# A change to a kernel

A Trainium2 kernel in Tile. Each change is traced through the code before it is run; then its result is given, and at the end why.

## The inputs

From the reference program:

~~~python
D_MODEL = 1024
BATCH = 1
SEQ = 128
DEPTH = 2
DEC_BATCH = 1
DEC_SEQ = 512
PAST_LEN = 128
GRID_W = 64
N_BRANCH = 4
BRANCH_W = 512
H_A = 8
N_A = 64
LORA_W = 64
LORA_A = 64
RWKV_GN_EPS = 64e-5
H_B = 8
NOPE = 64
ROPE = 32
VDIM = 64
Q_LORA = 256
KV_LORA = 128
ROPE_BASE = 10000.0
Q_BLOCK = 128
G_C = 4
CHUNK = 128
G_D = 4
NORM_EPS = 1e-6
IN_W = 5728
SHIFT_W = 1728
IN_SPLITS = (512, 1024, 1536, 1600, 1664, 1728, 2240, 2496, 2624, 2656, 3168, 3680, 4192, 4704, 5216)
kernel_name = 'hybrid_rwkv_mla_gmlp_fnet_diffusion_step'
~~~

The reference program's inputs, by name, type and shape:

~~~text
x_prompt: float32 [1, 128, 1024]
x_sample: float32 [1, 512, 1024]
state_rwkv_fwd: float32 [1, 2, 8, 64, 64]
state_rwkv_bwd: float32 [1, 2, 8, 64, 64]
cache_mla_ckv: float32 [1, 2, 128, 128]
cache_mla_krope: float32 [1, 2, 128, 32]
c: float32 [1, 1024]
c_ctx: float32 [1024]
norm_g: float32 [2, 1024]
w_ada: float32 [2, 1024, 3072]
b_ada: float32 [2, 3072]
w_in: float32 [2, 1024, 5728]
shift_mu: float32 [2, 1728]
rwkv_w0: float32 [2, 2, 512]
rwkv_w_up: float32 [2, 2, 64, 512]
rwkv_a0: float32 [2, 2, 512]
rwkv_a_up: float32 [2, 2, 64, 512]
rwkv_k_k: float32 [2, 512]
rwkv_k_a: float32 [2, 512]
rwkv_r_k: float32 [2, 8, 64]
rwkv_ln_g: float32 [2, 512]
rwkv_ln_b: float32 [2, 512]
mla_q_norm: float32 [2, 256]
mla_w_q_up: float32 [2, 256, 768]
mla_kv_norm: float32 [2, 128]
mla_w_kv_up: float32 [2, 128, 1024]
gmlp_ln_g: float32 [2, 512]
gmlp_ln_b: float32 [2, 512]
gmlp_w_s: float32 [2, 4, 128, 128]
gmlp_b_s: float32 [2, 4, 128]
w_branch: float32 [2, 4, 512, 1024]
w_merge: float32 [2, 1024, 4096]
b_merge: float32 [2, 4096]
w_out: float32 [2, 1024, 1024]
final_norm_g: float32 [1024]
~~~

## The kernel

This version passes the check below. Parts that the changes do not touch are left out, as marked.

~~~python
import math
from contextlib import ExitStack, contextmanager
import concourse.bass as bass
import concourse.tile as tile
from concourse import mybir
from concourse._compat import with_exitstack
F32 = mybir.dt.float32
F32R = mybir.dt.float32r
F16 = mybir.dt.float16
AF = mybir.ActivationFunctionType
ALU = mybir.AluOpType
PSUM = bass.MemoryType.PSUM
DRAM = bass.MemoryType.DRAM
AX = mybir.AxisListType
D = 1024
T = 640
TC = 128
TL = 512
# ... lines 19 to 24 stand in the diff
_o = 0
for _n, _c in (("ng", 8), ("bada", 48), ("mu", 14), ("kk", 4), ("ka", 4), ("rk", 4), ("lng", 4), ("lnb", 4),
               ("qn", 2), ("kvn", 1), ("bm", 32), ("wa0", 16)):
# ... lines 28 to 31 left out
C_BLK = 128
# ... lines 33 to 36 left out
C_SEL = C_I64 + 64
NC_ = C_SEL + 2
@with_exitstack
def trunk(ctx: ExitStack, tc: tile.TileContext, A: dict, O: dict, dbg: dict):
    nc = tc.nc
    mm = nc.tensor.matmul
    V, S_, G = nc.vector, nc.scalar, nc.gpsimd
    cst = ctx.enter_context(tc.tile_pool(name="cst", bufs=1))
    lay = ctx.enter_context(tc.tile_pool(name="lay", bufs=2))
    wp = ctx.enter_context(tc.tile_pool(name="wp", bufs=3))
    hp_ = ctx.enter_context(tc.tile_pool(name="hp", bufs=1))
    ev = ctx.enter_context(tc.tile_pool(name="ev", bufs=1))
    dr = ctx.enter_context(tc.tile_pool(name="dr", bufs=1, space=DRAM))
# ... lines 50 to 63 stand in the diff
        while True:
            try:
                next(g)
            except StopIteration as e:
                return e.value
    def mix(main, side, rate):
        owed = 0.0
        for _ in main:
            owed += rate
            while owed >= 1.0:
                next(side, None)
                owed -= 1.0
# ... lines 76 to 78 left out
    blk = con[:, C_BLK:C_BLK + 128]
# ... lines 80 to 82 left out
    i64 = con[:, C_I64:C_I64 + 64]
    sel = con[0:4, C_SEL:C_SEL + 2]
    ones = cst.tile([128, 128], F32, name="ones")
# ... lines 86 to 95 left out
    cond = cst.tile([128, 8, 2], F32, name="cond")
    nc.sync.dma_start(cond, A["cond"])
    cth = cst.tile([128, 8, 2], F32, name="cth")
# ... lines 99 to 104 stand in the diff
    def wload(src, n, leng=None):
        raw = wp.tile([128, 512], F32, tag="wr", name="wr", bufs=3)
        nc.sync.dma_start(raw[:, :n], src)
        hi = wp.tile([128, 512], F32R, tag="wh", name="wh", bufs=3)
        lo = wp.tile([128, 512], F32R, tag="wl", name="wl", bufs=3)
        split(hi[:, :n], lo[:, :n], raw[:, :n], leng)
        return hi, lo
    def dense(src, K, act, step=1):
        ps = dense_ps()
        ahi, alo = act
        for k0 in range(0, K, 4):
            hi, lo = wload(src[:, k0 * 128:(k0 + 4) * 128], 512)
            for k in range(k0, k0 + 4):
                c = slice((k - k0) * 128, (k - k0) * 128 + 128)
                for wt, at, stp in ((hi, ahi, 0), (hi, alo, 1), (lo, ahi, 2)):
                    for b in range(2):
                        mm(ps[:, b, :320], wt[:, c], at(k)[:, b * 320:b * 320 + 320],
                           start=(k == 0 and stp == 0), stop=(k == K - 1 and stp == 2))
                if (k + 1) % step == 0 and k + 1 < K:
                    yield
        return ps[:, :, :320]
    def v2(t):
        return t.rearrange("p (b n) -> p b n", b=2)
    def rsqrt(out, x, n=T):
        t = tmp(n)
        S_.activation(out, x, AF.Abs_reciprocal_sqrt)
# ... lines 131 to 144 stand in the diff
    def layer_params(l):
        vec = lay.tile([128, NV], F32, tag="vec", name="vec")
        nc.sync.dma_start(vec, A["vec"][l])
        def g(n):
# ... lines 149 to 187 stand in the diff
        h_hi = hp_.tile([128, 8, T], F32R, tag="hhi", name="hhi")
        h_lo = hp_.tile([128, 8, T], F32R, tag="hlo", name="hlo")
# ... lines 190 to 199 stand in the diff
            xr = tmp()
            V.tensor_mul(xr, xt[:, k, :], rstd)
            hf = tmp(tag="f")
            for sg, (t0, n, _) in enumerate(SEGS):
                S_.activation(h_hi[:, k, t0:t0 + n], xr[:, t0:t0 + n], AF.Identity,
                              bias=mod[:, k, sg:sg + 1], scale=s1[:, k, sg:sg + 1])
# ... lines 206 to 210 left out
        def win(c, step=1):
            return dense(A["w_in"][l, c], 8, H, step)
        def shifted(c, ps, out):
            z = tmp()
            S_.copy(v2(z), ps)
            s = tmp()
# ... lines 217 to 223 stand in the diff
            S_.activation(v2(th), ps, AF.Tanh, scale=0.5)
            V.scalar_tensor_tensor(v2(th), v2(th), 1.0, ps, op0=ALU.add, op1=ALU.mult)
            return th
        def to_spill(row, src):
            nc.sync.dma_start(spill[l][:, :, row, :].rearrange("c p t -> p c t"),
                              src.rearrange("p (c t) -> p c t", t=64))
        def put_o(n, kc, t):
            nc.sync.dma_start(odr[l][n, kc], t)
        def zget(i):
# ... lines 233 to 268 stand in the diff
                for c in range(4):
                    ps = yield from win(c0 + c)
                    if c0 in (25, 29):
                        z = tmp(tag="f")
                        S_.activation(v2(z), ps, AF.Gelu_apprx_tanh)
                    elif c0 == 37:
                        z = tmp(tag="f")
                        S_.copy(v2(z), ps)
                    else:
# ... lines 278 to 291 stand in the diff
                kr = xa[:, 6:8, :].rearrange("p a t -> p (a t)")[:, 0:768]
                nc.sync.dma_start(kr[64:96, T:768], A["ckrope"][l])
                S_.copy(kr[64:96, 0:TC], z[64:96, 0:TC])
# ... lines 295 to 304 left out
                def normed(cs, gain, n):
                    raw = xa[:, 4:6, :]
                    sq = tmp()
                    for i, c in enumerate(cs):
                        ps = yield from win(c)
                        S_.copy(v2(raw[:, i, :]), ps)
                        s2 = sq if i == 0 else tmp()
                        S_.activation(s2, raw[:, i, :], AF.Square)
# ... lines 313 to 321 stand in the diff
                        V.scalar_tensor_tensor(raw[:, i, :], raw[:, i, :], gain[:, i:i + 1], rs, op0=ALU.mult, op1=ALU.mult)
                    return raw
                ck = yield from normed((14,), p["kvn"], 128)
# ... lines 325 to 331 left out
                q = yield from normed((15, 16), p["qn"], 256)
                q_hi = ap_.tile([128, 2, T], F32R, name="qhi")
                q_lo = ap_.tile([128, 2, T], F32R, name="qlo")
# ... lines 335 to 342 stand in the diff
                        c_h, c_l = ck_hi[:, 128 * tt:128 * tt + 128], ck_lo[:, 128 * tt:128 * tt + 128]
                        mm(ps, c_h, wv_hi[:, 0:256], start=True, stop=False)
                        mm(ps, c_h, wv_lo[:, 0:256], start=False, stop=False)
                        mm(ps, c_l, wv_hi[:, 0:256], start=False, stop=True)
                        S_.copy(v_hi[:, tt, :], ps)
                        V.tensor_sub(v_lo[:, tt, :], ps, v_hi[:, tt, :].bitcast(F32))
                    return v_hi, v_lo
# ... lines 350 to 356 stand in the diff
                    for j in range(2):
                        src = ps[64 * j:64 * j + 64, :, :384]
                        dh = kt_hi[j][0:64, :].rearrange("p (b n) -> p b n", b=2)
                        S_.copy(dh, src)
# ... lines 361 to 367 stand in the diff
                            for i in range(2):
                                mm(ps[:, i, :320], a, b[:, k, i * 320:i * 320 + 320],
                                   start=(k == 0 and stp == 0), stop=(k == 1 and stp == 2))
# ... lines 371 to 378 left out
                    qh_hi = a2.tile([96, T], F32R, tag="qh", name="qhh")
                    qh_lo = a2.tile([96, T], F32R, tag="ql", name="qhl")
                    split(qh_hi, qh_lo, qf)
# ... lines 382 to 388 stand in the diff
                        for i in range(kn // hn):
                            mm(ps[:, i, :hn], a, kk_[:, k0 + i * hn:k0 + i * hn + hn], start=(stp == 0), stop=(stp == 2))
                    sv = ps[:, 0:kn // hn, :hn]
# ... lines 392 to 394 left out
                    pe = a2.tile([128, T], F32, tag="pe", name="pe", bufs=8) if b else a2.tile([128, TC], F32, tag="pc", name="pc")
                    S_.activation(pe[:, 0:kn].rearrange("p (b n) -> p b n", n=hn), sv, AF.Exp, bias=st[:, 1:2], scale=scale,
                                  accum_out=st[:, 2:3])
# ... lines 398 to 404 stand in the diff
                        src = pn[0][:, 0:128] if kt == 0 else pn[1 + b][:, 128 * (kt - 1):128 * kt]
                        nc.tensor.transpose(tp[:, 128 * b:128 * b + 128], src, ident)
                    ph = a2.tile([128, 512], F32R, tag="ph", name="ph")
                    pl = a2.tile([128, 512], F32R, tag="pl", name="pl")
                    w = 128 * n
                    S_.copy(ph[:, 0:w], tp[:, 0:w])
# ... lines 411 to 422 stand in the diff
                    if hd < 8:
# ... lines 424 to 444 stand in the diff
                    ps = yield from win(21 + c)
                    sg = silu2(ps)
# ... lines 447 to 453 stand in the diff
                def t1k(name, shape=(128, 4, 64), dt=F32):
                    return rw.tile(list(shape), dt, tag="t1", name=name, bufs=14)
                def t2k(name, shape):
                    return rw.tile([128] + list(shape), F32, tag="t2", name=name, bufs=8)
                def t05(name):
                    return rw.tile([128, 4, 64], F16, tag="th", name=name, bufs=6)
                def keep(name, shape, dt=F32):
                    return rw.tile([128] + list(shape), dt, tag="k" + name, name=name, bufs=3)
                def b3(ps):
                    return ps[:, 0:256].rearrange("p (a t) -> p a t", t=64)
                def bc(ap, n):
                    return ap[:, None, :].to_broadcast([128, n, ap.shape[-1]])
                def intra(seg, i, d):
                    t0, n, nch = SEGS[seg]
                    c0 = t0 // 64
                    ch = c0 + (i if d == 0 else nch - 1 - i)
                    first = i < nch // 2
                    rk = rw.tile([128, 16, 64], F32, tag="rk", name="rk", bufs=3)
                    nc.sync.dma_start(rk, spill[l][ch])
# ... lines 473 to 491 stand in the diff
                    V.tensor_scalar(lw, thw.rearrange("p a t -> p (a t)"), -0.5 * DECAY, -0.5 * DECAY, op0=ALU.mult, op1=ALU.add)
                    Lc = t1k("Lc", (128, 256))
                    V.tensor_tensor_scan(Lc, smask, lw, 0.0, op0=ALU.mult, op1=ALU.add)
# ... lines 495 to 501 left out
                    PC = keep("PC", (4,))
                    G.tensor_copy(PC, P[:, :, 64])
                    Pi, Pe = P[:, :, 1:65], P[:, :, 0:64]
# ... lines 505 to 517 stand in the diff
                    V.tensor_mul(Ks[:, :, 1, :], kt, IP)
                    V.scalar_tensor_tensor(IP, tha, 1.0, IP, op0=ALU.add, op1=ALU.mult)
                    V.tensor_mul(Ks[:, :, 0, :], IP, inp(3))
# ... lines 521 to 528 left out
                    for hp in range(4):
                        mm(ps[64:128, 128 * hp:128 * hp + 128], vb[:, hp, :], ident, start=True, stop=True)
                    ZZ = keep("ZZ", (4, 2, 64))
                    S_.copy(ZZ[64:128].rearrange("p a b c -> p (a b c)"), ps[64:128, :])
# ... lines 533 to 548 stand in the diff
                        S_.copy(AT[HALF[j]], GK[0:64, j])
                        S_.copy(AT16[HALF[j]], GK[0:64, j])
                    yield
# ... lines 552 to 554 left out
                    KT = keep("KT", (4, 2, 64))
                    S_.copy(KT.rearrange("p a b c -> p (a b c)"), ps)
                    yield
                    XZ = t1k("XZ", (128, 2, 4, 64), F16)
                    ps = bank1()
                    for u, j in units:
                        rr = HALF[j]
# ... lines 562 to 567 left out
                    for lev in range(1, 6):
# ... lines 569 to 576 left out
                        for u, j in units:
                            rr = HALF[j]
# ... lines 579 to 581 left out
                        XZ = t1k("XZ", (128, 2, 4, 64), F16) if lev < 5 else t2k("XZf", (2, 4, 64))
                        V.tensor_add(XZ.rearrange("p x a t -> p (x a t)"), old.rearrange("p x a t -> p (x a t)"), ps)
                        yield
                    Dm = t1k("Dm")
                    G.tensor_sub(Dm, bc(i64, 4), XZ[:, 0])
                    ps = bank1()
                    for u, j in units:
                        rr = HALF[j]
                        mm(ps[rr, 64 * u:64 * u + 64], AT[rr, u, :], XZ[rr, 0, u, :], start=True, stop=True)
                    V.tensor_add(Dm, Dm, b3(ps))
                    yield
# ... lines 593 to 602 stand in the diff
                    for u, j in units:
                        mm(ps[HALF[j], 64 * u:64 * u + 64], GK[hi_, j, u, :], ZZ[hi_, u, j, :], start=True, stop=True)
                    RV = keep("RV", (4, 64))
                    S_.copy(RV, b3(ps))
                    return Qs, ZZ, GR, Z1, RV, KT, PC, ch, first
                def chain(it, d, St):
                    Qs, ZZ, GR, Z1, RV, KT, PC, ch, first = it
                    ps = bank1()
                    for u, j in units:
                        rr = HALF[j]
# ... lines 613 to 678 left out
        def gmlp():
            with tc.tile_pool(name=f"cd{l}", bufs=1) as c1, tc.tile_pool(name=f"ce{l}", bufs=2) as c2:
                vg = c1.tile([128, 4, T], F32, name="vg")
                for c in range(4):
                    nc.sync.dma_start(vg[:, c, :], zdr[l][16 + c])
                gg = c1.tile([128, 2, 512], F32, name="gg")
                nc.sync.dma_start(gg, A["gmlp_ln"][l].partition_broadcast(128))
                bs = c1.tile([128, 4, 128], F32, name="bs")
                nc.sync.dma_start(bs, A["gmlp_bs"][l].partition_broadcast(128))
                ws = c1.tile([128, 4, 128], F32, name="ws")
                nc.sync.dma_start(ws, A["gmlp_ws"][l])
                mx = c1.tile([128, 4, T], F32, name="mx")
                st = c1.tile([128, 5, 2], F32, name="st")
                vt = c1.tile([128, 5, 512], F32, name="vt")
                for tt in range(5):
                    tp = bank1()
                    for c in range(4):
                        nc.tensor.transpose(tp[:, 128 * c:128 * c + 128], vg[:, c, 128 * tt:128 * tt + 128], ident)
                    bst = c2.tile([128, 6], F32, tag="bst", name="bst")
                    V.bn_stats(bst, tp)
                    V.bn_aggr(st[:, tt, :], bst)
                    S_.copy(vt[:, tt, :], tp)
                    yield
                rs = c1.tile([128, 5], F32, name="rs")
                x5 = c1.tile([128, 5], F32, name="x5")
                V.tensor_scalar_add(x5, st[:, :, 1], 1e-5)
                rsqrt(rs, x5, 5)
                yield
                for tt in range(5):
                    V.tensor_scalar(vt[:, tt, :], vt[:, tt, :], st[:, tt, 0:1], rs[:, tt:tt + 1], op0=ALU.subtract, op1=ALU.mult)
                    V.tensor_mul(vt[:, tt, :], vt[:, tt, :], gg[:, 0, :])
                    V.tensor_add(vt[:, tt, :], vt[:, tt, :], gg[:, 1, :])
                    yield
                    ps = bank1()
                    for c in range(4):
                        mm(ps[:, 128 * c:128 * c + 128], vt[:, tt, 128 * c:128 * c + 128], ws[:, c, :], start=True, stop=True)
                    V.tensor_add(mx[:, :, 128 * tt:128 * tt + 128], ps.rearrange("p (c t) -> p c t", c=4), bs)
                    yield
                for c in range(4):
                    u = zget(12 + c)
                    V.tensor_mul(u, u, mx[:, c, :])
                    sg = zget(4 + c)
                    V.scalar_tensor_tensor(sg, sg, 0.5, u, op0=ALU.mult, op1=ALU.mult)
                    put_o(2, c, sg)
                    yield
        def fourier():
            with tc.tile_pool(name=f"fd{l}", bufs=1) as c1, tc.tile_pool(name=f"fe{l}", bufs=2) as c2:
# ... lines 726 to 735 left out
                for g in range(4):
                    fz = zget(20 + g)
                    f_hi = c1.tile([128, T], F32R, tag="fh", name="fh")
                    f_lo = c1.tile([128, T], F32R, tag="fl", name="fl")
# ... lines 740 to 753 left out
                    def pos(tts, oe, ne, od, nd):
                        pse = (bank1(), bank1())
                        for half, (o, n) in enumerate(((oe, ne), (od, nd))):
                            for i, tt in enumerate(tts):
                                a, b = (x[:, tt, 128 * half:128 * half + 128] for x in (ab_hi, ab_lo))
                                fh, fl = (x[:, o + i * n:o + i * n + n] for x in (ft_hi, ft_lo))
# ... lines 760 to 766 left out
                    for t0, n, tts, oe, ne, od, nd in ((0, TC, (0,), oEc, 66, oDc, 64), (TC, TL, (1, 2, 3, 4), oE, 258, oD, 256)):
                        e, dd = pos(tts, oe, ne, od, nd)
# ... lines 769 to 771 left out
                        V.tensor_add(yv[:, t0 + m + 1:t0 + n][:, ::-1], e[:, 1:m], dd[:, 0:m - 1])
                        yield
                    sg = zget(8 + g)
# ... lines 775 to 805 stand in the diff
                    V.scalar_tensor_tensor(sg, sg, 0.5, yc, op0=ALU.mult, op1=ALU.mult)
                    put_o(0, c, sg)
                    yield
        def load_o(m1, n):
            hi, lo = [], []
# ... lines 811 to 814 left out
                a = m1.tile([128, T], F32R, tag="ob", name="ohi", bufs=12)
                b = m1.tile([128, T], F32R, tag="ob", name="olo", bufs=12)
# ... lines 817 to 820 left out
        def merge(m1, mg, n, first):
            o = load_o(m1, n)
            for m in range(8):
# ... lines 824 to 829 left out
                else:
                    V.scalar_tensor_tensor(v2(gt), v2(gt), 1.0, ps, op0=ALU.add, op1=ALU.mult)
                    G.tensor_add(mg[:, m, :], mg[:, m, :], gt)
                yield
# ... lines 834 to 863 stand in the diff
                run(merge(m1, mg, n, False))
# ... lines 865 to 876 stand in the diff
            acc = xpool.tile([128, T], F32, tag="acc", name="acc")
# ... lines 878 to 884 stand in the diff
                if l + 1 < L:
                    nc.sync.dma_start(xdr[m], xn[:, m, :])
# ... lines 887 to 890 left out
    def square_acc(acc, x, first):
        if first:
            S_.activation(acc, x, AF.Square)
        else:
            sq = tmp()
            S_.activation(sq, x, AF.Square)
            V.tensor_add(acc, acc, sq)
    psum_l = ctx.enter_context(ExitStack())
# ... lines 899 to 901 left out
    acc = xpool.tile([128, T], F32, tag="acc", name="acc0")
    for k in range(8):
        nc.scalar.dma_start(xt[:, k, :], A["x"][k])
    run(ada(0, 0, 4))
    for k in range(8):
# ... lines 907 to 916 stand in the diff
        o = tmp(tag="f")
        V.scalar_tensor_tensor(o, xt[:, k, :], fng[:, k:k + 1], rstd, op0=ALU.mult, op1=ALU.mult)
        nc.sync.dma_start(O["y"][k], o)
def _layout(i):
# ... lines 921 to 924 left out
    def ktile(w, m):
        K, M = w.shape
# ... lines 927 to 933 left out
    nm = ["r", "k", "v", "wdf", "wdb", "ad", "ga", "qd", "kvd", "kr", "gb", "u", "vc", "gc", "f", "gd"]
    c = {n: np.arange(sp[j], sp[j + 1]) for j, n in enumerate(nm)}
    swap = np.arange(32) ^ 1
    cols = np.concatenate([c["r"], c["k"], c["v"], c["wdf"], c["wdb"], c["ad"], c["kr"], c["kr"][swap], c["kvd"], c["qd"],
# ... lines 938 to 944 left out
    a["w_out"] = np.stack([ktile(i["w_out"][l], 128) for l in range(L)])
# ... lines 946 to 950 left out
    a["cckv"] = np.ascontiguousarray(i["cache_mla_ckv"][0].transpose(0, 2, 1))
    a["ckrope"] = np.ascontiguousarray(i["cache_mla_krope"][0].transpose(0, 2, 1))
# ... lines 953 to 960 stand in the diff
    vec = np.zeros((L, 128, NV), f)
    for l in range(L):
# ... lines 963 to 996 left out
    row = np.repeat(np.arange(TL // 64, dtype=f), 64)
# ... lines 998 to 1008 left out
    ch = np.arange(128)
# ... lines 1010 to 1024 left out
    A = {k: nc.dram_tensor(f"in_{k}", v.shape, mb.dt.from_np(v.dtype), kind="ExternalInput").ap() for k, v in arrays.items()}
# ... lines 1026 to 1035 left out
    return tuple(np.ascontiguousarray(o) for o in outs)
# ... lines 1037 to 1044 left out
~~~

## The check

Each version is built for the chip and then run in the instruction-level simulator with its race detector on. The run must end, and the outputs must be finite and agree with the reference within bounds. A version can fail by a data race, a semaphore race, a deadlock, NaN or inf, wrong values, a read of memory that it has not written, or a refusal by the build. The simulator fills memory that was never written with NaN and refuses most reads of bytes that still belong to an earlier tile. Tile gives a tile its slot at its first write; tiles of one tag take their slots in the order in which the code first writes them, while other ready work may be reordered; a deadlock over slots is found when the kernel is built.

## Change 1, to the kernel above

~~~diff
--- before.py
+++ after.py
@@ -19,6 +19,8 @@
 L = 2
 NORM_EPS = 1e-6
 GN_EPS = 64e-5
+RATE_A = 1.2
+RATE_R = 1.2
 DECAY = math.exp(-0.5)
 SEGS = ((0, TC, 2), (TC, TL, 8))
 VEC = {}
@@ -50,14 +52,18 @@
     xpool = ctx.enter_context(tc.tile_pool(name="xp", bufs=1))
     cur = {}
     @contextmanager
-    def banks(nd, nm):
-        with tc.tile_pool(name="pd", bufs=nd, space=PSUM) as a, tc.tile_pool(name="pm", bufs=nm, space=PSUM) as b:
-            cur["d"], cur["m"] = a, b
+    def banks(nd, nm, ns=0, no=0):
+        with ExitStack() as es:
+            for key, n in (("d", nd), ("m", nm), ("s", ns), ("o", no)):
+                if n:
+                    cur[key] = es.enter_context(tc.tile_pool(name="p" + key, bufs=n, space=PSUM))
             yield
     def bank1():
         return cur["m"].tile([128, 512], F32, tag="m1", name="m1")
     def dense_ps():
         return cur["d"].tile([128, 2, 512], F32, tag="d", name="dps")
+    def score_ps():
+        return cur["s"].tile([128, 2, 512], F32, tag="s", name="sps")
     def tmp(n=T, tag="t"):
         return ev.tile([128, T], F32, tag=tag, name=tag, bufs=5 if tag == "t" else 2)[:, :n]
     def run(g):
@@ -99,6 +105,9 @@
     S_.activation(cth, cond, AF.Tanh, scale=0.5)
     V.scalar_tensor_tensor(cth, cth, 1.0, cond, op0=ALU.add, op1=ALU.mult)
     V.tensor_scalar_mul(cth, cth, 0.5)
+    condS = cst.tile([128, 8, 4], F32R, name="condS")
+    V.tensor_copy(condS[:, :, 0:2], cth)
+    V.tensor_sub(condS[:, :, 2:4], cth, condS[:, :, 0:2].bitcast(F32))
     def split(hi, lo, src, leng=None):
         S_.copy(hi, src)
         (leng or G).tensor_sub(lo, src, hi.bitcast(F32))
@@ -131,14 +140,18 @@
         V.tensor_mul(t, out, out)
         V.scalar_tensor_tensor(t, t, -0.5, x, op0=ALU.mult, op1=ALU.mult)
         V.scalar_tensor_tensor(out, t, 1.5, out, op0=ALU.add, op1=ALU.mult)
-    def colsum(ps, lhs, rhs, first=True, last=True):
+    def colsum(lhs, rhs, use):
         for b in range(2):
-            mm(ps[:, b, :320], lhs, rhs[:, b * 320:b * 320 + 320], start=first, stop=last)
+            ps = bank1()[:, :320]
+            cols = slice(b * 320, b * 320 + 320)
+            mm(ps, lhs, rhs[:, cols], start=True, stop=True)
+            use(cols, ps)
     def tap(name, ap):
         if name in dbg:
             nc.sync.dma_start(dbg[name], ap)
     spill = [dr.tile([10, 128, 16, 64], F32, name=f"spill{l}") for l in range(L)]
     odr = [dr.tile([4, 4, 128, T], F32, name=f"odr{l}") for l in range(L)]
+    thdr = [dr.tile([10, 128, 16, 64], F32, name=f"thdr{l}") for l in range(L)]
     zdr = [dr.tile([24, 128, T], F32, name=f"zdr{l}") for l in range(L)]
     xdr = dr.tile([8, 128, T], F32, name="xdr")
     lp = {}
@@ -149,39 +162,35 @@
             o, c = VEC[n]
             return vec[:, o:o + c]
         p = {n: g(n) for n in VEC}
-        d = lay.tile([128, 14 + 14 + 4 + 8 + 32], F32, tag="der", name="der")
+        d = lay.tile([128, 14 + 14 + 4 + 4 + 32 + 16], F32, tag="der", name="der")
         V.tensor_scalar(d[:, 0:14], p["mu"], -1.0, 1.0, op0=ALU.mult, op1=ALU.add)
         V.tensor_scalar_mul(d[:, 14:28], p["mu"], 0.5)
         V.tensor_scalar_mul(d[:, 28:32], p["kk"], -0.5)
-        for dd in range(2):
-            V.tensor_scalar_mul(d[:, 32 + 4 * dd:36 + 4 * dd], p["ka"], 0.5)
-        V.tensor_scalar_mul(d[:, 40:72], p["bm"], 0.5)
-        p["omu"], p["hmu"], p["kkn"], p["kah"], p["bmh"] = d[:, 0:14], d[:, 14:28], d[:, 28:32], d[:, 32:40], d[:, 40:72]
+        V.tensor_scalar_mul(d[:, 32:36], p["ka"], 0.5)
+        V.tensor_scalar_mul(d[:, 36:68], p["bm"], 0.5)
+        V.tensor_scalar_mul(d[:, 68:84], p["wa0"], 0.5)
+        p["omu"], p["hmu"], p["kkn"], p["kah"], p["bmh"], p["wah"] = (
+            d[:, 0:14], d[:, 14:28], d[:, 28:32], d[:, 32:36], d[:, 36:68], d[:, 68:84])
         p["mod"] = lay.tile([128, 24, 2], F32, tag="mod", name="mod")
         lp[l] = p
     def ada(l, n0, n1):
         p = lp[l]
-        with tc.tile_pool(name=f"ada{l}_{n0}", bufs=1) as ap_:
-            condS = ap_.tile([128, 8, 128], F32R, name="condS")
-            G.memset(condS.bitcast(F32), 0.0)
-            V.tensor_copy(condS[:, :, 0:2], cth)
-            V.tensor_sub(condS[:, :, 2:4], cth, condS[:, :, 0:2].bitcast(F32))
-            tps = bank1()
-            for n in range(n0, n1):
-                ps = bank1()
-                for k in range(8):
-                    hi, lo = wload(A["w_ada"][l, n, k // 2, :, 512 * (k % 2):512 * (k % 2) + 512], 512, V if l == 0 else None)
-                    mm(ps, condS[:, k, :], hi, start=(k == 0), stop=False)
-                    mm(ps, condS[:, k, :], lo, start=False, stop=(k == 7))
-                    if k % 2:
-                        yield
-                row = tmp(512)[0:4, :]
-                S_.copy(row, ps[0:4, :])
-                for q in range(4):
-                    c = (n - n0) * 4 + q
-                    mm(tps[:, 2 * c:2 * c + 2], row[:, 128 * q:128 * q + 128], sel, start=True, stop=True)
-            a, b = n0 * 4, n1 * 4
-            V.tensor_add(p["mod"][:, a:b, :].rearrange("p m s -> p (m s)"), tps[:, 0:2 * (b - a)], p["bada"][:, 2 * a:2 * b])
+        tps = bank1()
+        for n in range(n0, n1):
+            ps = bank1()
+            for k in range(8):
+                hi, lo = wload(A["w_ada"][l, n, k // 2, :, 512 * (k % 2):512 * (k % 2) + 512], 512, V if l == 0 else None)
+                mm(ps[0:4, :], condS[:, k, :], hi, start=(k == 0), stop=False)
+                mm(ps[0:4, :], condS[:, k, :], lo, start=False, stop=(k == 7))
+                if k % 2:
+                    yield
+            row = tmp(512)[0:4, :]
+            S_.copy(row, ps[0:4, :])
+            for q in range(4):
+                c = (n - n0) * 4 + q
+                mm(tps[:, 2 * c:2 * c + 2], row[:, 128 * q:128 * q + 128], sel, start=True, stop=True)
+        a, b = n0 * 4, n1 * 4
+        V.tensor_add(p["mod"][:, a:b, :].rearrange("p m s -> p (m s)"), tps[:, 0:2 * (b - a)], p["bada"][:, 2 * a:2 * b])
     def layer(l, xt, acc):
         p = lp[l]
         mod = p["mod"]
@@ -190,10 +199,8 @@
         s1 = lay.tile([128, 8, 2], F32, tag="s1", name="s1")
         V.scalar_tensor_tensor(s1, mod[:, 8:16, :], 1.0, p["ng"][:, :, None].to_broadcast([128, 8, 2]),
                                op0=ALU.add, op1=ALU.mult)
-        ps = dense_ps()
-        colsum(ps, ones, acc)
         xm = tmp()
-        V.tensor_scalar(v2(xm), ps[:, :, :320], 1.0 / D, NORM_EPS, op0=ALU.mult, op1=ALU.add)
+        colsum(ones, acc, lambda c, ps: V.tensor_scalar(xm[:, c], ps, 1.0 / D, NORM_EPS, op0=ALU.mult, op1=ALU.add))
         rstd = tmp()
         rsqrt(rstd, xm)
         for k in range(8):
@@ -217,7 +224,7 @@
             V.tensor_add(s[:, 1:T - 1], z[:, 0:T - 2], z[:, 2:T])
             G.tensor_copy(s[:, 0:T:TC][:, 0:2], z[:, 1:T:TC][:, 0:2])
             G.tensor_copy(s[:, TC - 1:T:TL], z[:, TC - 2:T - 1:TL])
-            S_.mul(v2(z), ps, p["omu"][:, c:c + 1])
+            S_.mul(z, z, p["omu"][:, c:c + 1])
             V.scalar_tensor_tensor(out, s, p["hmu"][:, c:c + 1], z, op0=ALU.mult, op1=ALU.add)
         def silu2(ps, tag="t"):
             th = tmp(tag=tag)
@@ -233,36 +240,56 @@
             t = tmp()
             nc.sync.dma_start(t, zdr[l][i])
             return t
-        def proj_rkv():
-            with tc.tile_pool(name=f"kk{l}", bufs=2) as kp:
-                for c in range(4):
-                    ps = yield from win(4 + c)
-                    k = kp.tile([128, T], F32, tag="k", name="k")
-                    shifted(4 + c, ps, k)
-                    to_spill(4 + c, k)
-                    sq = tmp()
-                    S_.activation(sq, k, AF.Square, scale=p["kk"][:, c:c + 1])
-                    n2 = dense_ps()
-                    colsum(n2, blk, sq)
-                    V.tensor_scalar_max(v2(sq), n2[:, :, :320], 1e-24)
-                    rn = tmp()
-                    rsqrt(rn, sq)
-                    kh = kp.tile([128, T], F32, tag="kh", name="kh")
-                    V.scalar_tensor_tensor(kh, k, p["kkn"][:, c:c + 1], rn, op0=ALU.mult, op1=ALU.mult)
-                    to_spill(12 + c, kh)
-                    yield
-                for c in (0, 1, 2, 3, 8, 9, 10, 11):
-                    ps = yield from win(c)
-                    z = kp.tile([128, T], F32, tag="k", name="rv")
-                    shifted(c, ps, z)
-                    to_spill(c, z)
-                    yield
-                ps = yield from win(12)
-                z = kp.tile([128, T], F32, tag="k", name="wd")
-                shifted(12, ps, z)
-                S_.activation(TW[0:64, :], z[0:64, :], AF.Tanh)
+        def low_rank(kp, src, w):
+            for d in range(2):
+                x2 = kp.tile([128, T], F32R, tag="x2", name="x2")
+                t = tmp()[0:64, :]
+                fn = (AF.Tanh, AF.Copy)[w]
+                row = 64 if (d == 1 and w == 0) else 0
                 for t0, n, _ in SEGS:
-                    S_.activation(TW[64:128, t0:t0 + n][:, ::-1], z[64:128, t0:t0 + n], AF.Tanh)
+                    o = t[:, t0:t0 + n]
+                    S_.activation(o if d == 0 else o[:, ::-1], src[row:row + 64, t0:t0 + n], fn)
+                S_.copy(x2[0:64, :], t)
+                V.tensor_sub(x2[64:128, :], t, x2[0:64, :].bitcast(F32))
+                hi, lo = wload(A["lora_up"][l, d, w], 512)
+                yield
+                for hp in range(4):
+                    ps = dense_ps()
+                    c = slice(128 * hp, 128 * hp + 128)
+                    for b in range(2):
+                        mm(ps[:, b, :320], hi[:, c], x2[:, 320 * b:320 * b + 320], start=True, stop=False)
+                        mm(ps[:, b, :320], lo[0:64, c], x2[0:64, 320 * b:320 * b + 320], start=False, stop=True)
+                    row = 8 * d + 4 * w + hp
+                    th = tmp()
+                    S_.activation(v2(th), ps[:, :, :320], AF.Tanh, scale=0.5, bias=p["wah"][:, row:row + 1])
+                    nc.sync.dma_start(thdr[l][:, :, row, :].rearrange("c p t -> p c t"), th.rearrange("p (c t) -> p c t", t=64))
+                    yield
+        def proj_rkv(kp):
+            def unit(c, k, sq):
+                rn = tmp()
+                colsum(blk, sq, lambda q, ps: V.tensor_scalar_max(sq[:, q], ps, 1e-24))
+                rsqrt(rn, sq)
+                kh = kp.tile([128, T], F32, tag="kh", name="kh", bufs=1)
+                V.scalar_tensor_tensor(kh, k, p["kkn"][:, c:c + 1], rn, op0=ALU.mult, op1=ALU.mult)
+                to_spill(12 + c, kh)
+            ps = yield from win(12)
+            z = kp.tile([128, T], F32, tag="k", name="wd")
+            shifted(12, ps, z)
+            yield
+            yield from low_rank(kp, z, 0)
+            late = None
+            for c in (4, 5, 6, 7, 0, 1, 2, 3, 8, 9, 10, 11):
+                ps = yield from win(c)
+                z = kp.tile([128, T], F32, tag="k", name="rkv")
+                shifted(c, ps, z)
+                to_spill(c, z)
+                if late is not None:
+                    unit(*late)
+                    late = None
+                if 4 <= c < 8:
+                    sq = kp.tile([128, T], F32, tag="sq", name="sq")
+                    S_.activation(sq, z, AF.Square, scale=p["kk"][:, c - 4:c - 3])
+                    late = (c - 4, z, sq)
                 yield
         def fill():
             for base, c0 in ((16, 29), (20, 37), (12, 25), (4, 33), (8, 41), (0, 17)):
@@ -278,14 +305,12 @@
                         z = silu2(ps, "f")
                     nc.sync.dma_start(zdr[l][base + c], z)
                     yield
-        def attention():
+        def attention(kp, heads_begin):
             with tc.tile_pool(name=f"at{l}", bufs=1) as ap_, tc.tile_pool(name=f"a2{l}", bufs=2) as a2:
                 ps = yield from win(13)
-                z = tmp()
+                z = kp.tile([128, T], F32, tag="k", name="z13")
                 shifted(13, ps, z)
-                S_.copy(AD[0:64, :], z[0:64, :])
-                for t0, n, _ in SEGS:
-                    S_.copy(AD[64:128, t0:t0 + n][:, ::-1], z[0:64, t0:t0 + n])
+                yield from low_rank(kp, z, 1)
                 nc.sync.dma_start(O["krope"][l], z[64:96, 0:TC])
                 xa = xpool.tile([128, 8, T], F32, tag="x", name="xa")
                 att = xa[:, 0:4, :]
@@ -313,9 +338,7 @@
                         if i:
                             V.tensor_add(sq, sq, s2)
                         yield
-                    sps = dense_ps()
-                    colsum(sps, ones, sq)
-                    V.tensor_scalar(v2(sq), sps[:, :, :320], 1.0 / n, NORM_EPS, op0=ALU.mult, op1=ALU.add)
+                    colsum(ones, sq, lambda q, ps: V.tensor_scalar(sq[:, q], ps, 1.0 / n, NORM_EPS, op0=ALU.mult, op1=ALU.add))
                     rs = tmp()
                     rsqrt(rs, sq)
                     for i in range(len(cs)):
@@ -335,8 +358,8 @@
                 for i in range(2):
                     split(q_hi[:, i, :], q_lo[:, i, :], q[:, i, :], V)
                 def values(vhalf):
-                    v_hi = a2.tile([128, 6, 256], F32R, tag="vhi", name="vhi")
-                    v_lo = a2.tile([128, 6, 256], F32R, tag="vlo", name="vlo")
+                    v_hi = a2.tile([128, 6, 256], F32R, tag="vhi", name="vhi", bufs=1)
+                    v_lo = a2.tile([128, 6, 256], F32R, tag="vlo", name="vlo", bufs=1)
                     wv_hi, wv_lo = wload(A["w_v"][l, :, 256 * vhalf:256 * vhalf + 256], 256)
                     for tt in range(6):
                         ps = bank1()[:, 0:256]
@@ -350,7 +373,7 @@
                 scale = 96.0 ** -0.5
                 def keys(pr):
                     wk_hi, wk_lo = wload(A["w_k"][l, pr], 128)
-                    ps = dense_ps()
+                    ps = score_ps()
                     for a, b, stp in ((wk_hi, ck_hi, 0), (wk_hi, ck_lo, 1), (wk_lo, ck_hi, 2)):
                         for i in range(2):
                             mm(ps[:, i, :384], a[:, 0:128], b[:, i * 384:i * 384 + 384], start=(stp == 0), stop=(stp == 2))
@@ -361,7 +384,7 @@
                         V.tensor_sub(kt_lo[j][0:64, :].rearrange("p (b n) -> p b n", b=2), src, dh.bitcast(F32))
                 def queries(hd):
                     wq_hi, wq_lo = wload(A["w_q"][l, hd], 256)
-                    ps = dense_ps()
+                    ps = score_ps()
                     for k in range(2):
                         w1, w2 = wq_hi[:, 128 * k:128 * k + 128], wq_lo[:, 128 * k:128 * k + 128]
                         for a, b, stp in ((w1, q_hi, 0), (w1, q_lo, 1), (w2, q_hi, 2)):
@@ -382,7 +405,7 @@
                     return qh_hi, qh_lo
                 def scores(j, qh, b):
                     k0, kn = (0, TC) if b == 0 else (TC, T)
-                    ps = dense_ps()
+                    ps = score_ps()
                     hn = kn if b == 0 else 320
                     qa, qb = (t[:, 128 * b:128 * b + 128] for t in qh)
                     for a, kk_, stp in ((qa, kt_hi[j], 0), (qa, kt_lo[j], 1), (qb, kt_hi[j], 2)):
@@ -398,7 +421,7 @@
                     V.reciprocal(st[:, 3:4], st[:, 2:3])
                     (V if b % 2 else G).tensor_scalar_mul(pe[:, 0:kn], pe[:, 0:kn], st[:, 3:4])
                     return pe
-                def weighted(pn, vv, pr, j, o, kt):
+                def weighted(pn, vv, pr, j, kt, o):
                     n = 1 if kt == 0 else 4
                     tp = bank1()
                     for b in range(n):
@@ -411,12 +434,19 @@
                     V.tensor_sub(pl[:, 0:w], tp[:, 0:w], ph[:, 0:w].bitcast(F32))
                     vc0 = 128 * (pr % 2)
                     vh, vl = (t[:, kt, vc0:vc0 + 128] for t in vv)
-                    out = o[:, 0, 0:TC] if kt == 0 else o[:, 1, :]
+                    if kt == 0:
+                        oc = bank1()
+                    out = oc[:, 0:TC] if kt == 0 else o
                     first, last = kt < 2, kt in (0, 5)
                     mm(out, vh, ph[:, 0:w], start=first, stop=False)
                     mm(out, vl, ph[:, 0:w], start=False, stop=False)
                     mm(out, vh, pl[:, 0:w], start=False, stop=last)
+                    if last:
+                        r = slice(64 * j, 64 * j + 64)
+                        S_.copy(att[r, pr, 0:TC] if kt == 0 else att[r, pr, TC:T], out[r, :])
                 prev = None
+                yield
+                heads_begin()
                 vals = None
                 for hd in range(9):
                     pr, j = hd // 2, hd % 2
@@ -424,21 +454,19 @@
                         if j == 0:
                             keys(pr)
                         qh = queries(hd)
-                        if hd % 4 == 0:
-                            vals = values(hd // 4)
+                        if hd == 0:
+                            vals = values(0)
                     pn = []
                     if prev is not None:
-                        o = dense_ps()
+                        o = cur["o"].tile([128, 512], F32, tag="o", name="ops")
                     for b in range(6):
                         if hd < 8 and b < 5:
                             pn.append(scores(j, qh, b))
                         if prev is not None:
-                            weighted(prev[0], prev[1], prev[2], prev[3], o, b)
+                            weighted(*prev, b, o)
                         yield
-                    if prev is not None:
-                        r = slice(64 * prev[3], 64 * prev[3] + 64)
-                        S_.copy(att[r, prev[2], 0:TC], o[r, 0, 0:TC])
-                        S_.copy(att[r, prev[2], TC:T], o[r, 1, :])
+                    if hd == 4:
+                        vals = values(1)
                     prev = (pn, vals, pr, j)
                 tap(f"att{l}", att)
                 for c in range(4):
@@ -447,7 +475,7 @@
                     V.scalar_tensor_tensor(sg, sg, 0.5, att[:, c, :], op0=ALU.mult, op1=ALU.mult)
                     put_o(1, c, sg)
                     yield
-        def recurrence(y, ksum):
+        def recurrence(y):
             with tc.tile_pool(name=f"rw{l}", bufs=1) as rw:
                 units = [(u, j) for u in range(4) for j in range(2)]
                 HALF = (slice(0, 64), slice(64, 128))
@@ -473,19 +501,8 @@
                     def inp(kind):
                         a = rk[:, 4 * kind:4 * kind + 4, :]
                         return a if d == 0 else a[:, :, ::-1]
-                    ps = bank1()
-                    tcol = slice(t0 + 64 * i, t0 + 64 * i + 64)
-                    rr = HALF[d]
-                    for w in range(2):
-                        src = (TW, AD)[w]
-                        for hp in range(4):
-                            o = 256 * w + 64 * hp
-                            mm(ps[:, o:o + 64], lup[rr, w, 128 * hp:128 * hp + 128], src[rr, tcol], start=True, stop=True)
-                    yield
                     th = t2k("th", (8, 64))
-                    V.tensor_add(th, ps.rearrange("p (a t) -> p a t", t=64),
-                                 p["wa0"][:, 8 * d:8 * d + 8, None].to_broadcast([128, 8, 64]))
-                    S_.activation(th, th, AF.Tanh, scale=0.5)
+                    nc.sync.dma_start(th, thdr[l][c0 + i][:, 8 * d:8 * d + 8, :])
                     yield
                     thw, tha = th[:, 0:4, :], th[:, 4:8, :]
                     lw = t1k("lw", (128, 256))
@@ -505,13 +522,6 @@
                     kt = t1k("kt")
                     V.scalar_tensor_tensor(kt, tha, -1.0, p["kah"][:, 0:4, None].to_broadcast([128, 4, 64]), op0=ALU.add, op1=ALU.mult)
                     V.scalar_tensor_tensor(kt, kt, 1.0, inp(1), op0=ALU.add, op1=ALU.mult)
-                    dst = ksum[:, :, 64 * ch:64 * ch + 64]
-                    if d == 1:
-                        dst = dst[:, :, ::-1]
-                    if first:
-                        G.tensor_copy(dst, kt)
-                    else:
-                        G.tensor_add(dst, dst, kt)
                     yield
                     Ks = t2k("Ks", (4, 2, 64))
                     Qs = keep("Qs", (4, 2, 64))
@@ -533,16 +543,16 @@
                     yield
                     GK = t2k("GK", (2, 4, 64))
                     GR = keep("GR", (2, 4, 64))
-                    for j in range(2):
+                    gps = (bank1(), bank1())
+                    for u, j in units:
                         rr = HALF[j]
-                        ps = bank1()
-                        for u in range(4):
-                            mm(ps[:, 128 * u:128 * u + 128], Ks[rr, u].rearrange("p a t -> p (a t)"),
-                               Qs[rr, u].rearrange("p a t -> p (a t)"), start=True, stop=True)
-                        p8 = ps.rearrange("p (a t) -> p a t", t=128)
-                        for x, gx in enumerate((GK, GR)):
+                        mm(gps[j][:, 128 * u:128 * u + 128], Ks[rr, u].rearrange("p a t -> p (a t)"),
+                           Qs[rr, u].rearrange("p a t -> p (a t)"), start=True, stop=True)
+                    for x, gx in enumerate((GK, GR)):
+                        for j in range(2):
+                            p8 = gps[j].rearrange("p (a t) -> p a t", t=128)
                             V.tensor_mul(gx[:, j], p8[:, :, 64 * x:64 * x + 64], bc(maskG[:, 64 * x:64 * x + 64], 4))
-                        yield
+                    yield
                     AT = t1k("AT")
                     AT16 = t05("AT16")
                     for j in range(2):
@@ -593,10 +603,9 @@
                     ps = bank1()
                     for u, j in units:
                         rr = HALF[j]
-                        mm(ps[rr, 64 * u:64 * u + 64], XZ[rr, 0, u, :], i64[rr, :], start=True, stop=False)
-                        mm(ps[rr, 64 * u:64 * u + 64], Dm[rr, u, :], XZ[rr, 1, u, :], start=False, stop=True)
+                        mm(ps[rr, 64 * u:64 * u + 64], Dm[rr, u, :], XZ[rr, 1, u, :], start=True, stop=True)
                     Z1 = keep("Z1", (4, 64))
-                    S_.copy(Z1, b3(ps))
+                    V.tensor_add(Z1, XZ[:, 1], b3(ps))
                     yield
                     ps = bank1()
                     hi_ = HALF[1]
@@ -775,31 +784,31 @@
                     V.scalar_tensor_tensor(sg, sg, 0.5, yv, op0=ALU.mult, op1=ALU.mult)
                     put_o(3, g, sg)
                     yield
-        def rec_out(y, ksum):
+        def rec_out(y):
             with tc.tile_pool(name=f"gn{l}", bufs=2) as gp:
                 for c in range(4):
-                    ps = dense_ps()
-                    colsum(ps, blk, y[:, c, :])
+                    rv = gp.tile([128, 5, T], F32, tag="rv", name="rv")
+                    for i, (src, row) in enumerate(((spill, c), (spill, 8 + c), (spill, 4 + c), (thdr, 4 + c), (thdr, 12 + c))):
+                        nc.sync.dma_start(rv[:, i, :].rearrange("p (c t) -> p c t", t=64), src[l][:, :, row, :].rearrange("c p t -> p c t"))
                     yc = tmp()
-                    V.scalar_tensor_tensor(v2(yc), ps[:, :, :320], -1.0 / 64, v2(y[:, c, :]), op0=ALU.mult, op1=ALU.add)
+                    colsum(blk, y[:, c, :],
+                           lambda q, ps: V.scalar_tensor_tensor(yc[:, q], ps, -1.0 / 64, y[:, c, q], op0=ALU.mult, op1=ALU.add))
                     sq = tmp()
                     S_.activation(sq, yc, AF.Square)
                     yield
-                    ps = dense_ps()
-                    colsum(ps, blk, sq)
-                    V.tensor_scalar(v2(sq), ps[:, :, :320], 1.0 / 64, GN_EPS, op0=ALU.mult, op1=ALU.add)
+                    colsum(blk, sq, lambda q, ps: V.tensor_scalar(sq[:, q], ps, 1.0 / 64, GN_EPS, op0=ALU.mult, op1=ALU.add))
                     rs = tmp()
                     rsqrt(rs, sq)
                     yield
                     V.tensor_mul(yc, yc, rs)
                     V.tensor_scalar(yc, yc, p["lng"][:, c:c + 1], p["lnb"][:, c:c + 1], op0=ALU.mult, op1=ALU.add)
-                    rv = gp.tile([128, 2, T], F32, tag="rv", name="rv")
-                    for i, row in enumerate((c, 8 + c)):
-                        nc.sync.dma_start(rv[:, i, :].rearrange("p (c t) -> p c t", t=64), spill[l][:, :, row, :].rearrange("c p t -> p c t"))
-                    V.scalar_tensor_tensor(rv[:, 0, :], rv[:, 0, :], p["rk"][:, c:c + 1], ksum[:, c, :], op0=ALU.mult, op1=ALU.mult)
-                    ps = dense_ps()
-                    colsum(ps, blk, rv[:, 0, :])
-                    V.tensor_mul(v2(rv[:, 1, :]), v2(rv[:, 1, :]), ps[:, :, :320])
+                    ks = rv[:, 3, :]
+                    for t0, n, _ in SEGS:
+                        V.tensor_add(ks[:, t0:t0 + n], ks[:, t0:t0 + n], rv[:, 4, t0:t0 + n][:, ::-1])
+                    V.tensor_scalar(ks, ks, -2.0, p["kah"][:, c:c + 1], op0=ALU.add, op1=ALU.mult)
+                    V.scalar_tensor_tensor(ks, ks, 2.0, rv[:, 2, :], op0=ALU.add, op1=ALU.mult)
+                    V.scalar_tensor_tensor(ks, rv[:, 0, :], p["rk"][:, c:c + 1], ks, op0=ALU.mult, op1=ALU.mult)
+                    colsum(blk, ks, lambda q, ps: V.tensor_mul(rv[:, 1, q], rv[:, 1, q], ps))
                     V.tensor_add(yc, yc, rv[:, 1, :])
                     yield
                     sg = zget(c)
@@ -834,30 +843,27 @@
         def seq(*gs):
             for g in gs:
                 yield from g
-        with tc.tile_pool(name=f"rwk{l}", bufs=1) as rw_keep:
-            lup = rw_keep.tile([128, 2, 512], F32, name="lup")
-            nc.sync.dma_start(lup, A["lora_up"][l])
-            TW = rw_keep.tile([128, T], F32, name="TW")
-            AD = rw_keep.tile([128, T], F32, name="AD")
-            run(proj_rkv())
-            if l == 0:
-                run(ada(0, 4, 6))
+        def attention_psum():
             psum_l.close()
-            psum_l.enter_context(banks(3, 2))
-            fl = fill()
-            mix(attention(), fl, 0.8)
+            psum_l.enter_context(banks(1, 3, 1, 1))
+        fl = fill()
+        with tc.tile_pool(name=f"kk{l}", bufs=2) as kp:
+            rkv = proj_rkv(kp)
             psum_l.close()
-            psum_l.enter_context(banks(2, 4))
-            yk = xpool.tile([128, 8, T], F32, tag="x", name="yk")
-            y, ksum = yk[:, 0:4, :], yk[:, 4:8, :]
-            mix(recurrence(y, ksum), fl, 1.0)
-            run(fl)
-            tap(f"y{l}", y)
+            psum_l.enter_context(banks(2, 2, 1))
+            mix(attention(kp, attention_psum), seq(rkv, ada(0, 4, 6) if l == 0 else (), fl), RATE_A)
+            run(rkv)
+        psum_l.close()
+        psum_l.enter_context(banks(2, 4))
+        y = xpool.tile([128, 8, T], F32, tag="x", name="yk")[:, 0:4, :]
+        mix(recurrence(y), fl, RATE_R)
+        run(fl)
+        tap(f"y{l}", y)
         if l + 1 < L:
             layer_params(l + 1)
         with tc.tile_pool(name=f"mg{l}", bufs=1) as m1:
             mg = m1.tile([128, 8, T], F32, name="mg")
-            side = seq(gmlp(), fourier(), rec_out(y, ksum))
+            side = seq(gmlp(), fourier(), rec_out(y))
             mix(merge(m1, mg, 1, True), side, 1.0)
             run(side)
             for n in (2, 3, 0):
@@ -865,12 +871,10 @@
             tap(f"mg{l}", mg)
             gh = lay.tile([128, 8, 2], F32, tag="gh", name="gh")
             V.tensor_scalar_mul(gh, mod[:, 16:24, :], 0.5)
-            mh = [m1.tile([128, T], F32R, tag="ob", name=f"mh{i}", bufs=12) if i < 6 else None for i in range(8)]
-            mh = [t if t is not None else m1.tile([128, T], F32R, tag="mx", name=f"mh{i}", bufs=4) for i, t in enumerate(mh)]
-            ml = [m1.tile([128, T], F32R, tag="ob", name=f"ml{i}", bufs=12) if i < 6 else None for i in range(8)]
-            ml = [t if t is not None else m1.tile([128, T], F32R, tag="mx", name=f"ml{i}", bufs=4) for i, t in enumerate(ml)]
+            mh = hp_.tile([128, 8, T], F32R, tag="hhi", name="mh")
+            ml = hp_.tile([128, 8, T], F32R, tag="hlo", name="ml")
             for k in range(8):
-                split(mh[k], ml[k], mg[:, k, :], V)
+                split(mh[:, k, :], ml[:, k, :], mg[:, k, :], V)
             if l + 1 < L:
                 run(ada(l + 1, 0, 4))
             xn = xpool.tile([128, 8, T], F32, tag="x", name="xn")
@@ -878,7 +882,7 @@
             for m in range(8):
                 xo = tmp()
                 nc.sync.dma_start(xo, A["x"][m] if l == 0 else xdr[m])
-                ps = run(dense(A["w_out"][l, m], 8, (lambda k: mh[k], lambda k: ml[k])))
+                ps = run(dense(A["w_out"][l, m], 8, (lambda k: mh[:, k, :], lambda k: ml[:, k, :])))
                 for sg, b, o, a, n in ((0, 0, 0, 0, TC), (1, 0, TC, TC, 192), (1, 1, 0, 320, 320)):
                     V.scalar_tensor_tensor(xn[:, m, a:a + n], ps[:, b, o:o + n], gh[:, m, sg:sg + 1], xo[:, a:a + n],
                                            op0=ALU.mult, op1=ALU.add)
@@ -907,10 +911,8 @@
         square_acc(acc, xt[:, k, :], k == 0)
     for l in range(L):
         xt, acc = layer(l, xt, acc)
-    ps = dense_ps()
-    colsum(ps, ones, acc)
     xm = tmp()
-    V.tensor_scalar(v2(xm), ps[:, :, :320], 1.0 / D, NORM_EPS, op0=ALU.mult, op1=ALU.add)
+    colsum(ones, acc, lambda c, ps: V.tensor_scalar(xm[:, c], ps, 1.0 / D, NORM_EPS, op0=ALU.mult, op1=ALU.add))
     rstd = tmp()
     rsqrt(rstd, xm)
     for k in range(8):
@@ -953,8 +955,8 @@
     st = np.stack([i["state_rwkv_fwd"][0], i["state_rwkv_bwd"][0]], 1)
     st = st.transpose(0, 1, 2, 4, 3).reshape(L, 2, 4, 128, 64)
     a["state"] = np.ascontiguousarray(st.transpose(0, 3, 1, 2, 4).reshape(L, 128, 8, 64))
-    a["lora_up"] = np.ascontiguousarray(
-        np.stack([i["rwkv_w_up"], i["rwkv_a_up"]], 3).reshape(L, 128, 2, 512))
+    up = np.stack([i["rwkv_w_up"], i["rwkv_a_up"]], 2)
+    a["lora_up"] = np.concatenate([up, up], 3)
     a["gmlp_ln"] = np.stack([i["gmlp_ln_g"], i["gmlp_ln_b"]], 1)
     a["gmlp_bs"] = np.ascontiguousarray(i["gmlp_b_s"])
     a["gmlp_ws"] = np.ascontiguousarray(i["gmlp_w_s"].transpose(0, 3, 1, 2))
~~~

### Trace

1. Diff in order.
 - `RATE_A`, `RATE_R` added; `banks` gains pools "s" and "o"; `score_ps` added.
 - `condS` moves to `cst`, [128,8,4]; `ada` writes `ps[0:4, :]` and loses its pool.
 - `colsum` takes `bank1()` tiles and a callback; `thdr` is new in DRAM; `der` is relaid.
 - `shifted` scales `z`, not `ps`; `low_rank` is new; `proj_rkv` is reordered with a deferred `unit`.
 - Attention: `z13` in `kp`, `heads_begin`, `score_ps`, `vhi`/`vlo` with one buffer, output in "o" and `oc`.
 - Recurrence loads `th` by DMA, drops `ksum`, changes the GK/GR order and Z1.
 - `rec_out` rebuilds the key sum; the driver overlaps rkv with attention; `mh`/`ml` move to `hp_`; `lora_up` is repacked.

2. PSUM totals. `banks(2, 2, 1)`: 2·2 + 2 + 2 = 8 banks. `banks(1, 3, 1, 1)`: 2 + 3 + 2 + 1 = 8. `banks(2, 4)`: 4 + 4 = 8. The Trainium skill gives 8 banks of 2 KiB per partition, so each fits exactly; `[:, b, :320]` starts at a bank boundary.

3. Does `heads_begin` close PSUM pools while the side holds a dense tile? Attention's printed yields before it: win(13) 7, low_rank 2·(1+4) = 10, normed 8, normed 16, the bare `yield` 1: 42. On these printed yields 42·1.2 = 50.4, so 50 side steps. Side: win(12) 7 + 1, low_rank 10, giving 18; each later c takes 8. 50 − 18 = 32, on that count exactly four units. On that count the side rests at a unit's closing yield, holding only SBUF (`late`). Lines 295-304 and 325-331 are left out; a yield there would move this, and none is shown.

4. Is `ada(0, 4, 6)` finished before the seq generator is dropped? Attention in all, on its printed yields: 42 + 9·6 + 4·8 = 128 yields, 153 steps. rkv takes 18 + 12·8 = 114 and ada 8, so 122; step 123 writes `mod`. Finished, and `run(rkv)` then returns at once. `mod[:, 16:24]` is therefore written before `gh` reads it.

5. At the second close, on the printed yields, fl has made 153 − 122 = 31 steps in layer 0 and 39 in layer 1, both 7 mod 8: one dense tile with only k=7 outstanding. Can that lock? Its weights were loaded at k0=4, so its last six matmuls need no new slot and no new bank. Later dense tiles on those banks wait for its release, and nothing it needs waits on them. Tile's release depends on all accessors, and scheduling happens when the context ends. No cycle follows from printed lines, though on this count it remains a live access past a pool close.

6. In the tail, d has one slot and two users: attention's win(21+c) and fl. Can the `wh`/`wl` ring of 3 lock? A lock needs three waiting loads ahead of the running dense's second load. Between an attention dense's two loads lie 4 yields, 4.8 side steps; fl loads every 4 steps, so at most two intervene. The running dense's first load frees on use, which leaves a slot. Between fl's two loads, about 3.3 attention yields pass, so at most one. Closed.

7. Ring "k" has two buffers. `wd` is written at side step 8, `z13` just after attention's seventh yield, c=4 takes `wd`'s slot after low_rank's reads. c=5 must have `z13` free while c=4 is held for `unit`. The printed `z13` reads follow attention yield 17, about side step 20; c=5 writes at step 34. c=6 takes c=4's slot after `unit(0,…)` runs inside c=5. `sq` has two buffers, `kh` one that only the spill reads. Clean.

8. Low rank values. `lora_up[l,d,w]` is [128,512] with both halves equal. `hi[:, c]` against x2 gives hi·(xhi+xlo), and `lo[0:64, c]` adds lo·xhi. Tanh has scale 0.5 and bias `wah` = 0.5·`wa0`, the old result. Row 8d+4w+hp matches `8 * d:8 * d + 8`. d=1 is written reversed per segment, so chunk `c0 + i` is the old `tcol`. All 640 columns and 16 rows are written before recurrence reads. The two inputs of `tensor_sub` into `x2[64:128, :]` both start at partition 0, so the skill's different-quadrant rule for VectorE is not touched.

9. `ada` with 4 stationary columns: `ps[0:4, :]` is written and only those rows are read. `condS` columns 0:2 and 2:4 are both written. The PSUM page's first_mm clearing covers quadrant 0 of that bank, which holds no other group.

10. Attention head: values(0) at hd=0, values(1) after hd=4's loop, which has just consumed head 3. `prev` for head 4 gets half 1; head 8's loop uses it too. With one buffer the second waits only on earlier readers. `weighted(*prev, b, o)` binds (pn, vv, pr, j, kt, o). Group kt=1 starts, kt=5 stops in "o"; kt=0 starts and stops in `oc`, after `tp` is read out.

11. Key sum: each direction gave ((tha−1)·kah+1)·k; the new form is ((tha0+tha1−2)·kah+2)·k, with rows 4+c and 12+c and the reverse per segment. Equal. `rv[:, 2, :]` is spill row 4+c, which is k.

12. Z1 was X0ᵀ + Dmᵀ·X1, now X1 + Dmᵀ·X1. Is X1 the transpose of X0? Lines 562-567 and 579-581 are left out. Dm = I − X0 + ATᵀX0 reads as a residual, and (X0 + X0·Dm)ᵀ equals the new form exactly when X1 = X0ᵀ, which the old form also needed. They differ only by rounding.

13. SBUF: attention gains kp (7 tiles of 2560 = 17920 B), loses 9216 B of rwk and 12288 B of values. `rec_out`'s rv is 25600 B, after gmlp's roughly 38 KiB pool has closed. `mh`/`ml` reuse `hhi`/`hlo` after merge's last read. No growth worth adding up.

14. `colsum` in place: each half is reduced before its own columns are overwritten; two m slots serve it, and here `ada(0, 4, 6)` runs only once m=3, when the heads are nearly done.

15. The riskiest access is a dense tile surviving a pool switch; on the printed yields the count of 50 closes the first, and already-loaded k=7 weights close the second. Unseen yields are the residual doubt, with deadlock the likeliest failure. The forecast is that the version passes.

Verdict before the run: it passes the check (chance of passing: 72 in 100).

### Result

The version produced NaN or inf.

~~~text
NonfiniteError: zdr0_103 has 81920 nan elements, 100%
~~~

## Trying a fix

The 81920 NaN elements are one whole [128, 640] row read from `zdr0`, so a row never written. The change wraps `fl` in an unnamed `seq(...)`. When `mix(attention(...), ...)` returns, Python drops that wrapper, and closing a generator suspended at `yield from g` closes `g`, here `fl`. The later `mix(recurrence(y), fl, RATE_R)` gets nothing and `run(fl)` ends at once. Counting one yield in the left-out lines 295 to 304, `fl` made 154 − 122 = 32 steps in layer 0 at 8 per row: rows 16 to 19 were stored, the other 20 were not. `gmlp` loads rows 16 to 19 and then row 12, which was never stored, so row 12 is likely the one reported. Step 4 counted only `rkv` and `ada` before the drop. A repair can keep the wrapper alive until the fill is done; naming it and passing it on also carries any unfinished part. The later `side` already has a name.

~~~diff
--- before.py
+++ after.py
@@ -852,11 +852,12 @@
             psum_l.close()
             psum_l.enter_context(banks(2, 2, 1))
-            mix(attention(kp, attention_psum), seq(rkv, ada(0, 4, 6) if l == 0 else (), fl), RATE_A)
+            early = seq(rkv, ada(0, 4, 6) if l == 0 else (), fl)
+            mix(attention(kp, attention_psum), early, RATE_A)
             run(rkv)
         psum_l.close()
         psum_l.enter_context(banks(2, 4))
         y = xpool.tile([128, 8, T], F32, tag="x", name="yk")[:, 0:4, :]
-        mix(recurrence(y), fl, RATE_R)
-        run(fl)
+        mix(recurrence(y), early, RATE_R)
+        run(early)
         tap(f"y{l}", y)
         if l + 1 < L:
~~~

`early` stays referenced, so the recurrence resumes the fill in its fourth row, at that row's closing yield, and `run(early)` completes all 24 rows before `gmlp`. No tile is added. What the closed generator hid now appears: the fill beside the recurrence, carried across the second bank switch. The earlier kernel carried a fill across that switch too, and the recurrence's own tiles use only "m". A slot deadlock remains the main risk, but passing is likelier. Chance of passing: 80 in 100.

The patched version passed the check.

The run confirms that the wrapper's drop cut the fill short; the patched version was not run on a chip. The patch cures the fault and gives up none of the change; no printed line shows another place. "resumes the fill in its fourth row" is layer 0's count: in layer 1, 40 steps leave it at the closing yield of the fifth. "the recurrence's own tiles use only "m"" rests in part on left-out lines, 552 to 554 and 613 to 678 among them.

## Why change 1 failed

The rule is Python's, applied to the printed code: a suspended generator that loses its last reference is closed, and `yield from` passes the close on to the generator inside it. Before the change `mix(attention(), fl, 0.8)` passed `fl` itself, which the outer name kept alive. A chip would be harmed too: the code never issues those stores, so stale DRAM would enter the outputs.

The trace in hindsight. Step 4 is true in what it says of `ada` and `rkv`, but it stops short. It asks whether ada is finished "before the seq generator is dropped", so it saw the drop. It never asked what dropping does to `fl`, the generator in which `seq` then stands.

Step 5 builds on that. It takes the fourth dense of layer 0 as "live" with "only k=7 outstanding" and tests it for a lock. Its count of 31 misses a yield in the left-out lines 295 to 304: at 32 steps those last matmuls are issued before the close, in the failing version too. The same count lies behind step 15's "already-loaded k=7 weights". No dense tile crosses the second switch in either version, so the pass of the patched one says nothing of such a lock.

The printed code shows the slip: `yield from g` in `seq`, a `seq(...)` made in the call, and `fl` used again twice. `side = seq(gmlp(), fourier(), rec_out(y))` is safe because `side` holds it until `run(side)`. The trace named no second fault, and the passing run showed none.

To carry over. When a change wraps a generator that is used again later in a temporary `yield from` chain, check which generator is suspended when the wrapper is dropped. Closing the wrapper closes that one, and whatever it had still to issue, here the stores, is silently lost.
